# A change to a kernel

A Trainium2 kernel in raw Bass. Each change is traced through the code before it is run; then its result is given, and at the end why.

## The inputs

From the reference program:

~~~python
D_MODEL = 2048
BATCH = 1
SEQ = 256
DEPTH = 2
N_A_LAYERS = max(1, DEPTH // 2)
N_B_LAYERS = DEPTH - N_A_LAYERS
D_SGU = D_MODEL
SGU_CHUNK = 128
SGU_GROUPS = 16
SGU_GROUP_DIM = D_SGU // SGU_GROUPS
HEAD_DIM = 128
N_HEADS = D_MODEL // HEAD_DIM
MOBA_BLOCK = 256
MOBA_TOPK = 3
Q_CHUNK = 8
D_FF = -(-8 * D_MODEL // (3 * 256)) * 256
EPS = 1e-6
kernel_name = "yoco_sgu_moba_hybrid"
_drawn_inputs = setup_inputs
def setup_inputs(seed: int = 0) -> dict:
    key = jax.random.key(seed)
    ks = iter(jax.random.split(key, 32))
    f32 = jnp.float32
    nrm = lambda shape, scale: jax.random.normal(next(ks), shape, f32) * scale
    gain = lambda shape: 1.0 + 0.02 * jax.random.normal(next(ks), shape, f32)
    return {
        "x": jax.random.normal(next(ks), (BATCH, SEQ, D_MODEL), f32),
        "a_norm": gain((N_A_LAYERS, D_MODEL)),
        "a_w_in": nrm((N_A_LAYERS, D_MODEL, 2 * D_SGU), D_MODEL ** -0.5),
        "a_ln_g": gain((N_A_LAYERS, D_SGU)),
        "a_ln_b": nrm((N_A_LAYERS, D_SGU), 0.02),
        "a_w_s": nrm((N_A_LAYERS, SGU_GROUPS, SGU_CHUNK, SGU_CHUNK), SGU_CHUNK ** -0.5),
        "a_b_s": gain((N_A_LAYERS, SGU_GROUPS, SGU_CHUNK)),
        "a_w_out": nrm((N_A_LAYERS, D_SGU, D_MODEL), D_SGU ** -0.5),
        "kv_norm": gain((D_MODEL,)),
        "w_k": nrm((D_MODEL, D_MODEL), D_MODEL ** -0.5),
        "w_v": nrm((D_MODEL, D_MODEL), D_MODEL ** -0.5),
        "k_norm": gain((HEAD_DIM,)),
        "b_norm": gain((N_B_LAYERS, D_MODEL)),
        "b_w_q": nrm((N_B_LAYERS, D_MODEL, D_MODEL), D_MODEL ** -0.5),
        "b_q_norm": gain((N_B_LAYERS, HEAD_DIM)),
        "b_w_o": nrm((N_B_LAYERS, D_MODEL, D_MODEL), D_MODEL ** -0.5),
        "ffn_norm": gain((DEPTH, D_MODEL)),
        "ffn_w_gate": nrm((DEPTH, D_MODEL, D_FF), D_MODEL ** -0.5),
        "ffn_w_up": nrm((DEPTH, D_MODEL, D_FF), D_MODEL ** -0.5),
        "ffn_w_down": nrm((DEPTH, D_FF, D_MODEL), D_FF ** -0.5),
    }
def setup_inputs(seed=0):
    import zlib
    import numpy as np
    out = dict(_drawn_inputs(seed))
    spreads = {}
    factors = {'a_norm': 3.049,
     'a_ln_g': 7.11,
     'a_ln_b': 6.998,
     'a_b_s': 4.636,
     'kv_norm': 8.0,
     'k_norm': 8.0,
     'b_norm': 8.0,
     'b_q_norm': 8.0,
     'ffn_norm': 3.37}
    for name, (base, spread) in spreads.items():
        noise = np.random.default_rng([zlib.crc32(name.encode()), seed]).standard_normal(out[name].shape)
        drawn = base * np.exp(spread * noise) if base else spread * noise
        out[name] = __import__('jax').numpy.asarray(drawn.astype(out[name].dtype))
    for name, factor in factors.items():
        out[name] = (out[name] * factor).astype(out[name].dtype)
    return out
~~~

## The kernel

This version passes the check below. Parts that the changes do not touch are left out, as marked.

~~~python
from contextlib import ExitStack
import concourse.bass as bass
from concourse import mybir
F32 = mybir.dt.float32
F32R = mybir.dt.float32r
ACT = mybir.ActivationFunctionType
ALU = mybir.AluOpType
AX_X = mybir.AxisListType.X
P = 128
CH = 512
HG = 2
RAW = 4
RING = 4
EPS = 1e-6
# ... lines 15 to 18 left out
class Tally:
    def __init__(self, engine, sem):
        self.engine, self.sem = engine, sem
        self.base = self.n = self.per = 0
# ... lines 23 to 27 left out
    def wait(self):
        count = self.base + self.n
        self.engine.wait_ge(self.sem, count if self.i is None else self.i * self.per + count)
    def enter(self, i, per, first=0):
        self.base, self.n = self.base + self.n - first * per, 0
        self.i, self.per = i, per
    def leave(self, end):
        assert self.n == self.per, (self.n, self.per)
        self.base, self.n, self.i = self.base + self.per * end, 0, None
def yoco_kernel(nc, x, a_norm, a_w_in, a_ln_g, a_ln_b, a_w_s, a_b_s, a_w_out, kv_norm, w_k, w_v, k_norm,
                b_norm, b_w_q, b_q_norm, b_w_o, ffn_norm, ffn_w_gate, ffn_w_up, ffn_w_down, out):
    _, S, D = x.shape
    F = ffn_w_gate.shape[2]
    G = a_w_s.shape[1]
    TT = S // P
    KB = D // P
    FB = F // P
    NC = D // CH
    NF = F // CH
    HPC = CH // P
    assert TT == 2 and KB == 16 and NC == 4 and G == KB and HPC == 4 and k_norm.shape[0] == P
    assert a_w_s.shape[2] == P and NF == 11
    PARTS = ((0, 4), (4, 8), (8, 11))
# ... lines 51 to 53 left out
    def items(text):
        return [(w[0], int(w[1:])) for w in text.split()]
    def loads_of(text):
        return [items(w) for w in text.split(",")]
    ORDERS = {"first": items("g2 g3 g4 g5 u2 u3 g6 s0 g7 u4 u5 s1 u6 u7"),
              "chunk": items("g3 g4 g5 g6 s0 g7 u7 s1 u3 u4 s2 u5 u6"),
              "down 0": items("g2 g3 g4 g5 u2 u3 g6 g7 s0 u4 u5 s1 u6 u7"),
              "down 1": items("g2 g3 g4 g5 g6 g7 s0 u2 u3 u4 u5 s1 u6 u7"),
              "down middle": items("g2 g3 g4 g5 s0 u2 u3 s1 u4 u5")}
    LOADS = {"first": loads_of("g2 g3,g4 g5,u2 u3,g6 g7,s0,u4 u5,s1,u6 u7"),
             "chunk": loads_of("g3 g4,g5 g6,s0,g7 u7,s1,u3 u4,s2,u5 u6"),
# ... lines 65 to 70 stand in the diff
        return f"down {k[3]}"
    def order(k):
        return ORDERS[kind(k)]
    def loads(k):
        return LOADS[kind(k)]
    def pairs(k):
# ... lines 77 to 82 stand in the diff
    hg, n_pair, n_both = 3 * NC * KB // HG, 0, [0] * RAW
    for layer in range(2):
        reads = SLOT_READ[layer]
        reads += [("half group", hg - 6 + 2 * n) for n in range(RAW)]
        for p, (c0, c1) in enumerate(PARTS):
            blocks = [(layer, "chunk", c) for c in range(c0, c1)]
            if p in DOWN_PAIRS:
                blocks += [(layer, "down", p, half) for half in range(NC // 2)]
            else:
                blocks += [None, (layer, "down", p, "middle"), None]
            for k in blocks:
                if k is None:
                    DOWN_HG.setdefault((layer, p), []).append(hg)
                    DOWN_LOAD.setdefault((layer, p), []).append(len(reads) - RAW)
                    reads += [("half group", hg + 2 * g + 2) for g in range(c1 - c0)]
                    hg += 2 * (c1 - c0)
                    continue
                NUMBER[k] = len(NUMBER)
                if k[2] == 0 if k[1] == "chunk" else k[3] != 1:
                    FORMS[k] = len(FORMS) + 1
                PAIRS_BEFORE[k] = n_pair
                for item in order(k):
                    if item[0] == "s":
                        PAIR_OF[k, item[1]] = n_pair
# ... lines 107 to 112 stand in the diff
                    slot = len(reads) % RAW
                    n_both[slot] += len({m for m, _ in load}) > 1 or load[0][0] == "s"
                    for item in load:
# ... lines 116 to 121 stand in the diff
            hg_before["qkv"] = hg
            hg_before["wo"] = hg + 3 * NC * KB // HG
# ... lines 124 to 129 stand in the diff
               "h1": 5 * NC + NF, "out": 5 * NC + 2 * NF}
    WO_FIRST = [(c, g) for c in range(3) for g in range(3)] + [(c, 3) for c in range(3)]
    WO_BANK = (1, 2, 0, 1)
    WO_DONE = (20, 22, 24, 32)
    w_in_v = a_w_in[0, :, D:2 * D].rearrange("(k p) n -> p k n", p=P)
    w_in_u = a_w_in[0, :, 0:D].rearrange("(k p) n -> p k n", p=P)
# ... lines 136 to 142 left out
    w_o_k = b_w_o[0, :, :].rearrange("(k p) n -> p k n", p=P)
    x_tiles = x[0, :, :].rearrange("(t p) n -> p t n", p=P)
    out_tiles = out[0, :, :].rearrange("(t p) n -> p t n", p=P)
    with ExitStack() as ctx:
        def sb(name, shape, dt, scope=ctx):
            return scope.enter_context(nc.sbuf_tensor(name, shape, dt))
        def sem(name):
            return ctx.enter_context(nc.semaphore(name))
        sb("edge_low", [P, (-FIRST % LINE) // 4], F32)
        raw = sb("raw", [P, RAW, 2 * HG, CH], F32)
        w_hi = sb("w_hi", [P, RING, HG, CH], F32R)
        w_lo = sb("w_lo", [P, RING, HG, CH], F32R)
# ... lines 155 to 168 left out
        head_ss = sb("head_ss", [P, 2, TT, HPC], F32)
        head_rs = sb("head_rs", [P, 2, TT, HPC], F32)
# ... lines 171 to 214 left out
        acc_pair = [ctx.enter_context(nc.psum_tensor(f"acc{s}", [P, TT, CH], F32)) for s in range(3)]
        acc = [[acc_pair[s][:, t, :] for t in range(TT)] for s in range(3)]
        tr = [ctx.enter_context(nc.psum_tensor(f"tr{j}", [P, CH], F32)) for j in range(2)]
        x_banks = [None, acc[2], acc[1], tr]
        def x0_bank(kk):
            return (tr[0][:, 0:S], tr[1][:, 0:S], acc[1][0][:, 0:S], acc[1][0][:, S:2 * S])[kk]
# ... lines 221 to 226 stand in the diff
        lhs_hi = sem("lhs_hi")
        lhs_lo = sem("lhs_lo")
        res_saved = sem("res_saved")
        x_landed = [sem(f"x_landed{c}") for c in range(NC)]
        rows_landed, ws_landed, ln_landed = sem("rows_landed"), sem("ws_landed"), sem("ln_landed")
        a_row_landed, first_landed = sem("a_row_landed"), sem("first_landed")
# ... lines 233 to 245 left out
        s_landed = [sem(f"s_landed{n}") for n in range(RAW)]
        s_sums, s_cast, s_split, s_used = (sem(n) for n in ("s_sums", "s_cast", "s_split", "s_used"))
# ... lines 248 to 251 left out
        kq_raw, kq_squared, kq_ss, kq_rs = sem("kq_raw"), sem("kq_squared"), sem("kq_ss"), sem("kq_rs")
# ... lines 253 to 261 left out
        def _(sp):
            def load(slot, src, prev_hg):
                if prev_hg is not None:
                    sp.wait_ge(lo_split, prev_hg)
                sp.dma_start(raw[:, slot, :, :], src).then_inc(raw_landed[slot], 16)
            def load_unit(w, col, hg0):
                for j in range(KB // 4):
                    load(j, w[:, 4 * j:4 * j + 4, bass.ds(col, CH)], hg0 + 2 * j - 6)
            sp.dma_start(a_row[:, :], a_norm[0, :].rearrange("(k p) -> k p", p=P)).then_inc(a_row_landed, 16)
            def load_x(c):
                sp.dma_start(res[:, :, c * CH:(c + 1) * CH], x_tiles[:, :, c * CH:(c + 1) * CH])\
                    .then_inc(x_landed[c], 16)
            half = slice(0, CH // 2), slice(CH // 2, CH)
            sp.dma_start(res[:, :, half[0]], x_tiles[:, :, half[0]]).then_inc(x0_landed, 16)
            sp.dma_start(raw[:, 0, 0:HG, :], w_in_v[:, 0:HG, 0:CH]).then_inc(first_landed, 16)
            sp.dma_start(res[:, :, half[1]], x_tiles[:, :, half[1]]).then_inc(x_landed[0], 16)
            sp.dma_start(raw[:, 0, HG:2 * HG, :], w_in_v[:, HG:2 * HG, 0:CH]).then_inc(raw_landed[0], 16)
            load_x(1)
            sp.dma_start(raw[:, 1, 0:HG, :], w_in_v[:, 4:4 + HG, 0:CH]).then_inc(second_landed, 16)
            sp.dma_start(raw[:, 1, HG:2 * HG, :], w_in_v[:, 4 + HG:8, 0:CH]).then_inc(raw_landed[1], 16)
            for j in range(2, NC):
                load_x(j)
                load(j, w_in_v[:, 4 * j:4 * j + 4, 0:CH], None)
            with sp.Fori(1, NC) as i:
                load_unit(w_in_v, i * CH, i * 8)
            with sp.Fori(0, NC) as i:
                load_unit(w_in_u, i * CH, i * 8 + hg_before["u"])
            with sp.Fori(0, NC) as i:
# ... lines 290 to 296 stand in the diff
                    slot = n % RAW
                    m, q = load[0]
                    kb = slice(HG * q, HG * q + HG)
                    if m == "s":
                        sp.dma_start(raw[:, slot, 1:4:2, :], w_first[:, kb, :]).then_inc(s_landed[slot], 16)
                        sp.dma_start(raw[:, slot, 0:4:2, :], w_second[:, kb, :]).then_inc(raw_landed[slot], 16)
                    elif load[1][0] != m:
                        sp.dma_start(raw[:, slot, 0:HG, :], w_first[:, kb, :]).then_inc(s_landed[slot], 16)
                        sp.dma_start(raw[:, slot, HG:2 * HG, :], w_second[:, kb, :]).then_inc(raw_landed[slot], 16)
                    else:
                        w = w_first if m == "g" else w_second
                        sp.dma_start(raw[:, slot, :, :], w[:, HG * q:HG * q + 2 * HG, :]).then_inc(raw_landed[slot], 16)
                    n += 1
                return n
            def gate_up(layer, c, n):
                cols = slice(c * CH, (c + 1) * CH)
                return block_loads((layer, "chunk", c), w_gate_k[layer][:, :, cols], w_up_k[layer][:, :, cols], n)
            def down(layer, p, n):
                c0, c1 = PARTS[p]
                if p in DOWN_PAIRS:
                    for half in range(NC // 2):
                        w = [w_down_k[layer][:, 4 * c0:4 * c1, c * CH:(c + 1) * CH] for c in (2 * half, 2 * half + 1)]
                        n = block_loads((layer, "down", p, half), *w, n)
                    return n
                for c in (0, NC - 1):
                    for k in range(4 * c0, 4 * c1, 4):
                        slot_free(layer, n)
                        slot = n % RAW
                        sp.dma_start(raw[:, slot, :, :], w_down_k[layer][:, k:k + 4, c * CH:(c + 1) * CH])\
                            .then_inc(raw_landed[slot], 16)
                        n += 1
                    if c == 0:
                        w = [w_down_k[layer][:, 4 * c0:4 * c1, m * CH:(m + 1) * CH] for m in (1, 2)]
                        n = block_loads((layer, "down", p, "middle"), *w, n)
                return n
            def feed_forward(layer):
                n = RAW
                for p, (c0, c1) in enumerate(PARTS):
                    for c in range(c0, c1):
# ... lines 336 to 342 stand in the diff
            with sp.Fori(1, NC) as i:
                load_unit(w_v_k, i * CH, i * 24 + base)
# ... lines 345 to 352 stand in the diff
                sp.dma_start(out_tiles[:, :, c * CH:(c + 1) * CH], res[:, :, c * CH:(c + 1) * CH])\
                    .then_inc(stored, 16)
            for t in range(TT):
                if t == 0:
                    sp.wait_ge(tile_added, 1)
                else:
                    sp.wait_ge(staged, batches["out"])
                sp.dma_start(out_tiles[:, t, (NC - 1) * CH:NC * CH], res[:, t, (NC - 1) * CH:NC * CH])\
                    .then_inc(stored, 16)
            sp.wait_ge(stored, 16 * (NC + 1))
        @block.gpsimd
        def _(pool):
# ... lines 365 to 368 left out
            nc.gpsimd.affine_select(out=ident[:, :], in_=ident[:, :], compare_op=ALU.not_equal, fill=1.0,
                                    base=0, pattern=[[-1, P]], channel_multiplier=1).then_inc(ident_ready, 1)
            for n, v in enumerate((kv_norm, b_norm[0, :], ffn_norm[0, :], ffn_norm[1, :])):
# ... lines 372 to 375 left out
            def inverse_root(dst, src, scale, eps, done):
                step.inc(nc.gpsimd.tensor_scalar(dst, src, scale, eps, ALU.mult, ALU.add))
                step.wait()
                nc.gpsimd.tensor_tensor(dst, dst, power[:, 0:dst.shape[1]], ALU.pow).then_inc(done, 1)
            def norm(n):
                pool.wait_ge(ms_ready, n + 1)
                inverse_root(rstd[:, n, :], rstd[:, n, :], 1.0 / D, EPS, rstd_ready)
            norm(0)
            pool.dma_start(w_s_nat[:, :, :], a_w_s[0, :, :, :].rearrange("g t s -> t g s")).then_inc(ws_landed, 16)
            pool.dma_start(ln_gain[:, :], a_ln_g[0, :].partition_broadcast(P)).then_inc(ln_landed, 16)
            pool.dma_start(ln_bias[:, :], a_ln_b[0, :].partition_broadcast(P)).then_inc(ln_landed, 16)
            pool.wait_ge(ws_landed, 16)
            nc.gpsimd.affine_select(out=w_s_nat[:, :, :], in_=w_s_nat[:, :, :], compare_op=ALU.is_ge, fill=0.0,
                                    base=0, pattern=[[0, G], [-1, P]], channel_multiplier=1).then_inc(ws_masked, 1)
# ... lines 390 to 410 stand in the diff
            slot_n = [0] * RAW
            def split(m, j, slot_count=None, gain=None):
                raw_slot = j // 2 % RAW
                if isinstance(m, int) and m == 0:
                    first_split()
                    return
                if isinstance(m, int) and m == 2:
                    act.wait_ge(second_landed, 16)
                elif j % 2 == 0 or isinstance(m, int) and m in (1, 3):
                    act.wait_ge(raw_landed[raw_slot], slot_count)
                if not (isinstance(m, int) and m < RING):
                    act.wait_ge(w_used, m - (RING - 1))
                src = raw[:, raw_slot, (j % 2) * HG:(j % 2 + 1) * HG, :]
                dst = w_hi[:, j % RING, :, :]
                if gain is None:
                    nc.scalar.activation(dst, src, ACT.Copy).then_inc(hi_split, 1)
                    return
                for k in range(HG):
                    kb = HG * (j % (KB // HG)) + k
                    ins = nc.scalar.activation(dst[:, k, :], src[:, k, :], ACT.Copy,
                                               scale=gains[:, gain + kb:gain + kb + 1])
                ins.then_inc(hi_split, 1)
# ... lines 433 to 437 left out
            def landed(units, i=None, per=1, n=0):
                return [((slot_n[s] + n + 1) * 16) if i is None else i * (16 * per) + (slot_n[s] + n + 1) * 16
                        for s in range(RAW)]
            def advance(units):
                for s in range(RAW):
                    slot_n[s] += units
            def lhs_hi_part(b, hi, kb, gain=None, banks=tr):
                act.wait_ge(transposed, b + 1)
                for j in range(2):
                    if gain is None:
                        dst = hi[:, bass.ds(kb + 2 * j, 2), :].rearrange("p k s -> p (k s)")
                        ins = nc.scalar.activation(dst, banks[j][:, :], ACT.Copy)
                    else:
                        for k in range(2):
                            kk = kb + 2 * j + k
                            ins = nc.scalar.activation(hi[:, kk, :], banks[j][:, k * S:(k + 1) * S], ACT.Copy,
                                                       scale=gains[:, gain + kk:gain + kk + 1])
# ... lines 455 to 464 left out
            nc.scalar.activation(gains[:, 0:KB], acc[0][0][:, 0:KB], ACT.Copy).then_inc(gains_ready, 1)
            act.wait_ge(gains_ready, 1)
            def other_gains():
                act.wait_ge(rows_transposed, 2)
                nc.scalar.activation(gains[:, KB:6 * KB], acc[2][0][:, 0:5 * KB], ACT.Copy).then_inc(gains_ready, 1)
            def x0_hi_row(kk):
                act.wait_ge(x0_transposed if kk < 2 else transposed, 1)
                ins = nc.scalar.activation(a_hi[:, kk, :], x0_bank(kk), ACT.Copy,
                                           scale=gains[:, A_NORM + kk:A_NORM + kk + 1])
# ... lines 474 to 477 left out
            def first_split():
                for k in range(HG):
# ... lines 480 to 482 left out
                    nc.scalar.activation(w_hi[:, 0, k, :], raw[:, 0, k, :], ACT.Copy)\
                        .then_inc(first_hi if k < HG - 1 else hi_split, 1)
            def x_hi_part(c):
                lhs_hi_part(c, a_hi, HPC * c, A_NORM, x_banks[c])
            def read_v(c):
                act.wait_ge(w_used, hg_before["v"] + 8 * (c + 1))
# ... lines 489 to 516 left out
            def take_wsT():
                act.wait_ge(wsT_done, 1)
                for n, bank in enumerate((tr[0], tr[1], acc[2][0], acc[2][1])):
                    ins = nc.scalar.activation(w_sT[:, 4 * n:4 * n + 4, :].rearrange("p g s -> p (g s)"),
                                               bank[:, :], ACT.Copy)
                ins.then_inc(wsT_ready, 1)
            def read_u(c):
                act.wait_ge(w_used, hg_before["u"] + 8 * (c + 1))
                if c:
                    act.wait_ge(staged, c)
                for t in range(TT):
                    ins = nc.scalar.activation(u_nat[:, t, :], acc[c % 2][t][:, :],
                                               ACT.Gelu_apprx_tanh, scale=rstd[:, 0, t:t + 1])
                ins.then_inc(u_ready, 1)
            for c in range(NC):
# ... lines 532 to 534 left out
                unit(hg_before["u"] + 8 * c, landed(NC, n=c), hooks)
            advance(NC)
            for c in range(NC):
# ... lines 538 to 540 left out
                unit(hg_before["wout"] + 8 * c, landed(NC, n=c), hooks)
            advance(NC)
            def pair_hi(n, slot, both, count):
                act.wait_ge(s_landed[slot], 16 * both)
                act.wait_ge(raw_landed[slot], 16 * count)
                def part(k, operands, src):
                    if n:
                        act.wait_ge(s_used, n * 3 + (k - 2))
                    nc.scalar.activation(s_hi[:, operands, :], src, ACT.Copy).then_inc(s_cast, 1)
                part(0, slice(0, 3), raw[:, slot, 1:4, :])
                act.wait_ge(s_sums, n * 3 + 3)
                part(1, slice(5, 7), sums_b[:, 2:4, :])
                part(2, slice(3, 5), sums_b[:, 0:2, :])
# ... lines 554 to 561 stand in the diff
            def feed_forward(layer, norm, last_save, last_lhs):
                b0, b_end = batches[f"h{layer}"], batches["x2"]
                before = slot_n[0]
                def read_p1(k):
                    act.wait_ge(s_used, 3 * (LAST_PAIR[k] + 1))
                    nc.scalar.activation(sums_b[:, 0, :], acc[2][0][:, :], ACT.Copy).then_inc(p1_ready, 1)
                def silu(c):
                    act.wait_ge(gate_ready, NUMBER[layer, "chunk", c] + 1)
                    act.wait_ge(rstd_ready, norm + 1)
                    for t in range(TT):
                        ins = nc.scalar.activation(stage[:, t, :], stage[:, t, :], ACT.Silu, scale=rstd[:, norm, t:t + 1])
# ... lines 573 to 575 left out
                def block_hi(k, hooks):
                    for item in order(k):
                        slot, count = in_slot(LOAD_OF[k, item])
                        both = BOTH_OF[k, item]
                        if item[0] == "s":
                            pair_hi(PAIR_OF[k, item[1]], slot, both, before + count)
                        else:
                            load, = [w for w in loads(k) if item in w]
                            half = load.index(item)
                            if half == 0 and load[1][0] != item[0]:
                                plain_hi(HG_OF[k, item], slot, half, s_landed[slot], both)
                            else:
                                plain_hi(HG_OF[k, item], slot, half, raw_landed[slot], before + count)
                        for work in hooks.get(item, ()):
                            work()
                for p, (c0, c1) in enumerate(PARTS):
                    for c in range(c0, c1):
                        k = layer, "chunk", c
# ... lines 594 to 596 left out
                        elif c > c0:
                            hooks = {("g", 4): [lambda: read_p1((layer, "chunk", c - 1))], ("g", 5): [lambda: silu(c - 1)],
# ... lines 599 to 610 left out
                    def plain_columns(c, hooks):
                        for j in range(2 * (c1 - c0)):
                            slot, count = in_slot(DOWN_LOAD[layer, p][c > 0] + j // 2)
# ... lines 614 to 621 left out
                    first = {1: [lambda: read_p1(k)], 2: [lambda: silu(c1 - 1)], 3: [lambda: hidden_hi(c1 - 1, c0)]}
                    middle = {("g", 2): [lambda: forms_hi_part(FORMS[km], fh_hi)]}
# ... lines 624 to 633 left out
            base = hg_before["qkv"]
            def read_val(i):
                act.wait_ge(w_used, i * 24 + (base + 8))
                act.wait_ge(rstd_ready, 3)
                for t in range(TT):
                    ins = nc.scalar.activation(val[:, t, bass.ds(i * CH, CH)], acc[0][t][:, :], ACT.Copy,
                                               scale=rstd[:, 2, t:t + 1])
                ins.then_inc(val_ready, 1)
            def read_kq(i, n):
                act.wait_ge(w_used, i * 24 + (base + 16 + 8 * n))
                dst = (k_nat, q_nat)[n]
# ... lines 645 to 649 left out
                if n == 0:
                    if not isinstance(i, int):
                        act.wait_ge(kq_ss, i * 2)
                else:
                    act.wait_ge(kq_ss, i * 2 + 1)
# ... lines 655 to 657 left out
            def take_kqT(i, n):
                act.wait_ge(kq_transposed, i * 2 + (n + 1))
                dst = (kT, qT)[n]
# ... lines 661 to 675 left out
            def o_hi_part(i, h):
                act.wait_ge(pv_done, i * HPC + (h + 1))
                dst = o_hi[:, bass.ds(i * HPC + h, 1), :].rearrange("p k s -> p (k s)")
                nc.scalar.activation(dst, tr[1][:, 0:S], ACT.Copy).then_inc(o_hi_ready, 1)
# ... lines 680 to 718 left out
        def _(dve):
            step = Tally(dve, dve_step)
            def split(m, j, gain=None):
# ... lines 722 to 724 left out
                dve.wait_ge(hi_split, m + 1)
                src = raw[:, j // 2 % RAW, (j % 2) * HG:(j % 2 + 1) * HG, :]
                hi, lo = w_hi[:, j % RING, :, :].bitcast(F32), w_lo[:, j % RING, :, :]
                if gain is None:
                    nc.vector.tensor_tensor(lo, src, hi, ALU.subtract).then_inc(lo_split, 1)
# ... lines 730 to 735 left out
                ins.then_inc(lo_split, 1)
# ... lines 737 to 741 left out
            def lhs_lo_part(b, hi, lo, kb, gain=None, banks=tr):
                dve.wait_ge(lhs_hi, b + 1)
                for j in range(2):
                    if gain is None:
                        h = hi[:, bass.ds(kb + 2 * j, 2), :].rearrange("p k s -> p (k s)").bitcast(F32)
                        dst = lo[:, bass.ds(kb + 2 * j, 2), :].rearrange("p k s -> p (k s)")
# ... lines 748 to 767 left out
            def forms_end(n):
# ... lines 769 to 773 left out
                nc.vector.tensor_tensor(s4, a12, s2, ALU.add).then_inc(forms_ready, 1)
            def forms_lo_part(count, hi, lo):
                dve.wait_ge(forms_hi, count)
                nc.vector.tensor_tensor(lo[:, :, :], sums_b[:, 0:lo.shape[1], :], hi[:, :, :].bitcast(F32), ALU.subtract)\
                    .then_inc(forms_lo, 1)
            def add_residual(done, c, b, saved, in_place=False, bank=None, signal=staged, norm=None):
# ... lines 780 to 784 left out
                for t in range(TT):
                    old = res[:, t, c * CH:(c + 1) * CH]
                    from_ = acc[c % 2 if bank is None else bank][t]
                    dst = old if in_place else stage[:, t, :]
# ... lines 789 to 794 left out
            def total_squares(n, saved):
                dve.wait_ge(res_saved, saved)
                nc.vector.tensor_reduce(rstd[:, n, :], sums[:, n, :, :], AX_X, ALU.add).then_inc(ms_ready, 1)
# ... lines 798 to 848 left out
            def first_split():
                for k in range(HG):
                    x0_lo_row(k)
                    dve.wait_ge(first_hi if k < HG - 1 else hi_split, 1)
                    nc.vector.tensor_tensor(w_lo[:, 0, k, :], raw[:, 0, k, :], w_hi[:, 0, k, :].bitcast(F32),
                                            ALU.subtract).then_inc(first_lo if k < HG - 1 else lo_split, 1)
# ... lines 855 to 880 left out
            def pair_sums(n, slot, both, count):
                if n:
                    dve.wait_ge(s_split, n)
                dve.wait_ge(s_landed[slot], 16 * both)
                dve.wait_ge(raw_landed[slot], 16 * count)
                nc.vector.tensor_tensor(sums_b[:, 0:2, :], raw[:, slot, 0:1, :].to_broadcast([P, 2, CH]),
                                        raw[:, slot, 1:3, :], ALU.subtract).then_inc(s_sums, 1)
# ... lines 888 to 893 left out
            def plain_lo(m, slot, half):
                dve.wait_ge(hi_split, m + 1)
                nc.vector.tensor_tensor(w_lo[:, m % RING, :, :], raw[:, slot, half * HG:(half + 1) * HG, :],
                                        w_hi[:, m % RING, :, :].bitcast(F32), ALU.subtract).then_inc(lo_split, 1)
            def pair_lo(n, slot):
# ... lines 899 to 905 left out
                nc.vector.tensor_tensor(s_lo[:, 3:5, :], sums_b[:, 0:2, :], s_hi[:, 3:5, :].bitcast(F32), ALU.subtract)\
                    .then_inc(s_split, 1)
            def feed_forward(layer, norm, first_hooks):
                b0, b_end = batches[f"h{layer}"], batches["x2"]
                def bank_sums(k, batch):
                    p6, p7, p5 = acc[2][1], tr[1], tr[0]
                    dve.wait_ge(p1_ready, NUMBER[k] + 1)
# ... lines 913 to 919 left out
                    dve.wait_ge(gate_ready, NUMBER[k] + 1)
# ... lines 921 to 929 left out
                def hidden(c):
                    second_sums((layer, "chunk", c))
# ... lines 932 to 934 left out
                def add_columns(c, src, signal=part_added):
                    step.wait()
                    for t in range(TT):
                        old = res[:, t, c * CH:(c + 1) * CH]
                        ins = nc.vector.scalar_tensor_tensor(out=old, in0=src[:, t, :], scalar=rstd[:, norm, t:t + 1],
                                                             in1=old, op0=ALU.mult, op1=ALU.add)
                    ins.then_inc(signal, 1)
                def x2_columns(c, src):
# ... lines 943 to 945 left out
                    for t in range(TT):
                        ins = nc.vector.scalar_tensor_tensor(out=stage[:, t, :], in0=src[:, t, :], scalar=rstd[:, norm, t:t + 1],
                                                             in1=res[:, t, c * CH:(c + 1) * CH], op0=ALU.mult, op1=ALU.add)
                    ins.then_inc(staged, 1)
                def down_sums(p, half):
                    bank_sums((layer, "down", p, half), b0 + PARTS[p][1])
                def down_first(half):
                    add_columns(2 * half, stage)
                def down_second(p, half):
                    second_sums((layer, "down", p, half))
                    add_columns(2 * half + 1, sums_b[:, 1:3, :])
# ... lines 957 to 959 left out
                def sums(k, q, added=None):
                    if added is not None:
                        dve.wait_ge(part_added, added)
                    slot, count = in_slot(LOAD_OF[k, ("s", q)])
                    pair_sums(PAIR_OF[k, q], slot, BOTH_OF[k, ("s", q)], before + count)
                def block_lo(k, hooks):
                    for item in order(k):
# ... lines 967 to 973 stand in the diff
                            work()
                for p, (c0, c1) in enumerate(PARTS):
                    added = NC * ((len(PARTS) - 1) * layer + p)
                    for c in range(c0, c1):
                        k = layer, "chunk", c
                        if c == 0:
# ... lines 980 to 985 left out
                        else:
# ... lines 987 to 993 left out
                            else:
                                hooks[("g", 4)] = [lambda: down_sums(p - 1, 1)]
                                hooks[("g", 5)] = [lambda: down_second(p - 1, 1)]
                                hooks[("g", 6)] = [lambda: sums(k, 0, added - 1)]
                                hooks[("s", 0)] = [lambda: down_first(1)]
                        block_lo(k, hooks)
                    if p in DOWN_PAIRS:
                        k0, k1 = ((layer, "down", p, half) for half in range(2))
# ... lines 1002 to 1008 left out
                        block_lo(k1, {("g", 3): [lambda: down_sums(p, 0), lambda: down_first(0)], ("g", 5): [lambda: down_second(p, 0)],
                                      ("g", 7): [lambda: sums(k1, 0, added + 2)], ("u", 4): [lambda: sums(k1, 1)]})
                        continue
                    k = layer, "chunk", c1 - 1
                    def plain_columns(c, hooks):
                        for j in range(2 * (c1 - c0)):
                            slot, _ = in_slot(DOWN_LOAD[layer, p][c > 0] + j // 2)
# ... lines 1016 to 1026 left out
                    end = DOWN_HG[layer, p][0] + 2 * (c1 - c0)
                    first = {1: [lambda: gate_sums(c1 - 1)], 2: [lambda: hidden(c1 - 1)], 3: [lambda: hidden_lo(c1 - 1, c0)],
# ... lines 1029 to 1031 left out
                    middle = {("g", 2): [lambda: forms_lo_part(FORMS[km], fh_hi, fh_lo)],
# ... lines 1033 to 1057 left out
            base = hg_before["qkv"]
            last_x2 = batches["x2"] + NC - 1
            def square_sums(i, n):
                dve.wait_ge(kq_squared, i * 2 + (n + 1))
                nc.vector.tensor_reduce(head_ss[:, n, :, :], sq_nat[:, :, :, :], AX_X, ALU.add).then_inc(kq_ss, 1)
            def norm_heads(i, n):
                dve.wait_ge(kq_rs, i * 2 + (n + 1))
# ... lines 1065 to 1099 left out
            def qkv_body(i, first):
# ... lines 1101 to 1108 left out
                for n, gain in enumerate((KV_NORM, KV_NORM, B_NORM)):
                    unit(i * 24 + (base + 8 * n),
                         {j - 8 * n: f for j, f in hooks.items() if 8 * n <= j < 8 * n + 8}, gain=gain)
            qkv_body(0, True)
            dve.wait_ge(mask_ready, 2)
            with dve.Fori(1, NC) as i:
                step.enter(i, 2 * HPC, first=1)
# ... lines 1116 to 1118 left out
            def x3(c):
                return [lambda: add_residual(hg_before["wo"] + WO_DONE[c], c, batches["x3"] + c, 2 * NC + c, bank=WO_BANK[c])]
# ... lines 1121 to 1125 left out
            unit(hg_before["wo"], hooks, n=24)
            unit(hg_before["wo"] + 24, {2: x3_lo(0) + x3(1), 5: x3_lo(1) + x3(2), 7: x3_lo(2)})
# ... lines 1128 to 1131 left out
            for t in range(TT):
# ... lines 1133 to 1136 left out
                old = res[:, t, (NC - 1) * CH:NC * CH]
                nc.vector.scalar_tensor_tensor(out=old, in0=acc[2][t][:, :], scalar=rstd[:, 3, t:t + 1],
                                               in1=old, op0=ALU.mult, op1=ALU.add)\
                    .then_inc(tile_added if t == 0 else staged, 1)
        @block.tensor
        def _(pe):
# ... lines 1143 to 1149 stand in the diff
                        pe.wait_ge(x0_lo, k + 1)
                        pe.wait_ge(first_lo if k < HG - 1 else lo_split, 1)
                    for t in range(TT):
                        tok = slice(t * P, (t + 1) * P)
                        nc.tensor.matmul(acc[s][t][:, :], hi[:, kb, tok], w_hi[:, slot, k, :],
                                         start=kb == 0, stop=False)
                        nc.tensor.matmul(acc[s][t][:, :], hi[:, kb, tok], w_lo[:, slot, k, :],
                                         start=False, stop=False)
                        ins = nc.tensor.matmul(acc[s][t][:, :], lo[:, kb, tok], w_hi[:, slot, k, :],
# ... lines 1159 to 1165 stand in the diff
                        for k in range(HG):
                            kb = HG * (j + d) + k
                            slot = (j0 + d) % RING
                            nc.tensor.matmul(acc[s][t][:, :], h_hi[:, kb, tok], w_hi[:, slot, k, :],
                                             start=False, stop=False)
                            nc.tensor.matmul(acc[s][t][:, :], h_hi[:, kb, tok], w_lo[:, slot, k, :],
                                             start=False, stop=False)
                            ins = nc.tensor.matmul(acc[s][t][:, :], h_lo[:, kb, tok], w_hi[:, slot, k, :],
# ... lines 1174 to 1178 left out
            def unit(m0, hi, lo, s, hooks={}, lhs_waits={}, j0=0, n=KB // HG, n_all=None):
                for j in range(n):
                    if j in lhs_waits:
                        pe.wait_ge(lhs_lo, lhs_waits[j])
                    half_group(m0 + j, hi, lo, s, j, (j0 + j) % RING, n_all or n)
                    for work in hooks.get(j, ()):
                        work()
            def transpose_batch(b, src=None, banks=tr):
                if src is None:
                    pe.wait_ge(staged, b + 1 - NC)
                    pe.wait_ge(lhs_lo, b)
                for j in range(2):
                    for k in range(2):
                        for t in range(TT):
                            blk = slice((2 * j + k) * P, (2 * j + k + 1) * P)
                            from_ = stage[:, t, blk] if src is None else src[:, t, blk]
# ... lines 1195 to 1197 left out
            def keep_busy(n):
                for _ in range(n):
# ... lines 1200 to 1232 left out
            for n, bank in enumerate((tr[0], tr[1], acc[2][0], acc[2][1])):
# ... lines 1234 to 1249 left out
            for c in range(NC):
# ... lines 1251 to 1254 left out
                unit(hg_before["u"] + 8 * c, a_hi, a_lo, c % 2, gated_hooks(c - 1) if c else {})
            last = batches["gated"] + NC - 1
            pe.wait_ge(u_ready, NC - 1)
            unit(hg_before["wout"], g_hi, g_lo, 0, gated_hooks(NC - 1), {0: last, 6: last + 1})
            pe.wait_ge(u_ready, NC)
            unit(hg_before["wout"] + 8, g_hi, g_lo, 1, {3: [lambda: transpose_batch(batches["x1"])]})
            with pe.Fori(1, NC // 2) as i:
                for s in range(2):
                    pe.wait_ge(staged, i * 2 + (batches["x1"] - NC + s - 1))
                    unit(i * 16 + (hg_before["wout"] + 8 * s), g_hi, g_lo, s,
                         {3: [lambda s=s: transpose_batch(i * 2 + (batches["x1"] + s - 1))]})
            def products(bank, lhs, rhs_hi, rhs_lo, start, stop):
                hi, lo = lhs
                nc.tensor.matmul(bank[:, :], hi, rhs_hi, start=start, stop=False)
# ... lines 1269 to 1275 stand in the diff
                        tok = slice(t * P, (t + 1) * P)
                        ins = products(acc[s][t], (lhs_hi[:, kb, tok], lhs_lo[:, kb, tok]),
                                       w_hi[:, m % RING, k, :], w_lo[:, m % RING, k, :],
                                       start[t] and k == 0, stop and k == HG - 1)
                ins.then_inc(w_used, 1)
            def pair(n, operands, p, first, last, start_up, tr_read):
# ... lines 1282 to 1291 left out
                products(acc[2][0], block(e, 0), *b11, start=first, stop=last)
# ... lines 1293 to 1295 left out
                products(acc[2][1], form(s2), *t2, start=first, stop=last)
# ... lines 1297 to 1299 left out
                pe.wait_ge(s_split, n + 1)
                products(tr[0], form(s1), *t1, start=first, stop=last)
                products(tr[1], form(s3), *t3, start=first, stop=last).then_inc(s_used, 1)
            def feed_forward(layer):
                b0 = batches[f"h{layer}"]
                b_end = batches["x2" if layer == 0 else "out"]
                def block_products(k, operands, tr_read, waits, hooks):
                    begun = set()
                    for item in order(k):
                        m, q = item
                        for work in waits.get(item, ()):
# ... lines 1311 to 1323 left out
                for p, (c0, c1) in enumerate(PARTS):
                    added = NC * ((len(PARTS) - 1) * layer + p)
                    operands = a_hi, a_lo, f_hi, f_lo
                    for c in range(c0, c1):
# ... lines 1328 to 1335 left out
                        elif c > c0:
                            waits = {("g", 3): [lambda: pe.wait_ge(gate_ready, NUMBER[layer, "chunk", c - 1] + 1)],
                                     ("s", 0): [lambda: pe.wait_ge(staged, b0 + c - NC)]}
                            hooks = {("g", 4): [lambda: transpose_batch(b0 + c - 1)]}
                        else:
                            waits = {("g", 3): [lambda: pe.wait_ge(gate_ready, NUMBER[layer, "down", p - 1, 1] + 1)],
                                     ("s", 0): [lambda: pe.wait_ge(part_added, added - 1)]}
                        block_products(k, operands, b0 + c, waits, hooks)
                    k = layer, "chunk", c1 - 1
                    if p in DOWN_PAIRS:
                        operands = h_hi, h_lo, fh_hi, fh_lo
                        k0, k1 = ((layer, "down", p, half) for half in range(2))
                        block_products(k0, operands, b0 + c1, {
                            ("g", 2): [lambda: pe.wait_ge(gate_ready, NUMBER[k] + 1), lambda: pe.wait_ge(lhs_lo, b0 + c1 - 1)],
# ... lines 1350 to 1353 left out
                        block_products(k1, operands, None, {
                            ("g", 2): [lambda: pe.wait_ge(gate_ready, NUMBER[k0] + 1)],
                            ("s", 0): [lambda: pe.wait_ge(part_added, added + 2)]}, {})
                        continue
                    n = 2 * (c1 - c0)
                    first, last = DOWN_HG[layer, p]
                    km = layer, "down", p, "middle"
                    pe.wait_ge(gate_ready, NUMBER[k] + 1)
# ... lines 1362 to 1367 left out
                    pe.wait_ge(gate_ready, NUMBER[km] + 1)
# ... lines 1369 to 1417 left out
            base = hg_before["qkv"]
            def qkv_body(i, hooks, lhs_waits):
                for n in range(3):
# ... lines 1421 to 1427 left out
                    unit(i * 24 + (base + 8 * n), a_hi, a_lo, n,
                         {j - 8 * n: f for j, f in hooks.items() if 8 * n <= j < 8 * n + 8}, lhs_waits if n == 0 else {})
# ... lines 1430 to 1460 left out
def kernel(**inputs):
# ... lines 1462 to 1467 left out
    for name in _INS:
        a = _np.ascontiguousarray(inputs[name])
        arrays[f"in_{name}_dram"] = a
        args.append(nc.dram_tensor(f"in_{name}_dram", a.shape, _mybir.dt.from_np(a.dtype), kind="ExternalInput").ap())
    shape = tuple(inputs["x"].shape)
    args.append(nc.dram_tensor("out_0_dram", shape, _mybir.dt.float32, kind="ExternalOutput").ap())
# ... lines 1474 to 1476 left out
~~~

## The check

Each version is built for the chip and then run in the instruction-level simulator with its race detector on. The run must end, and the outputs must be finite and agree with the reference within bounds. A version can fail by a data race, a semaphore race, a deadlock, NaN or inf, wrong values, a read of memory that it has not written, or a refusal by the build. The simulator fills memory that was never written with NaN and refuses most reads of bytes that still belong to an earlier tile.

## Change 1, to the kernel above

~~~diff
--- before.py
+++ after.py
@@ -65,6 +65,7 @@
              "down 0": loads_of("g2 g3,g4 g5,u2 u3,g6 g7,s0,u4 u5,s1,u6 u7"),
              "down 1": loads_of("g2 g3,g4 g5,g6 g7,s0,u2 u3,u4 u5,s1,u6 u7"),
              "down middle": loads_of("g2 g3,g4 g5,s0,u2 u3,s1,u4 u5")}
+    ADDED = {"chunk": items("g5 g6"), "first": [], "down 0": [], "down 1": [], "down middle": []}
     def kind(k):
         if k[1] == "chunk":
             return "chunk" if k[2] else "first"
@@ -77,6 +78,7 @@
         return [q for m, q in order(k) if m == "s"]
     HG_OF, PAIR_OF, LOAD_OF, BOTH_OF, LAST_PAIR, END_OF, DOWN_HG, NUMBER = {}, {}, {}, {}, {}, {}, {}, {}
     PAIRS_BEFORE, DOWN_LOAD = {}, {}
+    ADDED_HG = []
     FORMS = {}
     SLOT_READ = {0: [], 1: []}
     hg_before = {"v": 0, "u": NC * KB // HG, "wout": 2 * NC * KB // HG}
@@ -107,6 +109,8 @@
                         n_pair += 1
                     else:
                         HG_OF[k, item] = hg
+                        if item in ADDED[kind(k)]:
+                            ADDED_HG.append(hg)
                         hg += 1
                 LAST_PAIR[k], END_OF[k] = n_pair - 1, hg
                 for load in loads(k):
@@ -116,6 +120,7 @@
                         LOAD_OF[k, item], BOTH_OF[k, item] = len(reads) - RAW, n_both[slot]
                     end = load[-1]
                     reads.append(("pair", PAIR_OF[k, end[1]] + 1) if end[0] == "s" else
+                                 ("added", HG_OF[k, end]) if end in ADDED[kind(k)] else
                                  ("half group", HG_OF[k, end] + 1))
         assert hg % RING == 0 and len(reads) % RAW == 0
         if layer == 0:
@@ -124,6 +129,13 @@
             hg = hg_before["wo"] + NC * KB // HG
     HG_END = hg
     LAYER_LOADS = len(SLOT_READ[0]) - RAW
+    def n_split(n):
+        return n - sum(1 for m in ADDED_HG if m < n)
+    def n_neg(m):
+        return ADDED_HG.index(m) + 1
+    def n_added(m):
+        return sum(1 for n in ADDED_HG if n <= m and n % RING == m % RING)
+    qkv_split = hg_before["qkv"] - n_split(hg_before["qkv"])
     def in_slot(load):
         return load % RAW, load // RAW + 1
     batches = {"x": 0, "gated": NC, "x1": 2 * NC, "h0": 3 * NC, "x2": 3 * NC + NF, "x3": 4 * NC + NF,
@@ -221,6 +233,7 @@
         raw_landed = [sem(f"raw_landed{s}") for s in range(RAW)]
         hi_split = sem("hi_split")
         lo_split = sem("lo_split")
+        neg_ready, lo_added = sem("neg_ready"), [sem(f"lo_added{n}") for n in range(RING)]
         w_used = sem("w_used")
         staged = sem("staged")
         transposed = sem("transposed")
@@ -290,7 +303,12 @@
                 load_unit(w_out_k, i * CH, i * 8 + hg_before["wout"])
             def slot_free(layer, n):
                 what, count = SLOT_READ[layer][n - RAW]
-                sp.wait_ge(s_split if what == "pair" else lo_split, count)
+                if what == "pair":
+                    sp.wait_ge(s_split, count)
+                elif what == "added":
+                    sp.wait_ge(lo_added[count % RING], 16 * n_added(count))
+                else:
+                    sp.wait_ge(lo_split, n_split(count))
             def block_loads(k, w_first, w_second, n):
                 for load in loads(k):
                     slot_free(k[0], n)
@@ -336,7 +354,7 @@
                         n = gate_up(layer, c, n)
                     n = down(layer, p, n)
             feed_forward(0)
-            base = hg_before["qkv"]
+            base = hg_before["qkv"] - qkv_split
             load_unit(w_v_k, 0, base)
             load_unit(w_k_k, 0, base + 8)
             load_unit(w_q_k, 0, base + 16)
@@ -345,8 +363,8 @@
                 load_unit(w_k_k, i * CH, i * 24 + (base + 8))
                 load_unit(w_q_k, i * CH, i * 24 + (base + 16))
             for n, (c, g) in enumerate(WO_FIRST):
-                load(n % RAW, w_o_k[:, 4 * g:4 * g + 4, c * CH:(c + 1) * CH], hg_before["wo"] + 2 * n - 6)
-            load_unit(w_o_k, (NC - 1) * CH, (NC - 1) * 8 + hg_before["wo"])
+                load(n % RAW, w_o_k[:, 4 * g:4 * g + 4, c * CH:(c + 1) * CH], hg_before["wo"] - qkv_split + 2 * n - 6)
+            load_unit(w_o_k, (NC - 1) * CH, (NC - 1) * 8 + hg_before["wo"] - qkv_split)
             feed_forward(1)
             for c in range(NC - 1):
                 sp.wait_ge(staged, batches["out"] + c + 1 - NC)
@@ -390,21 +408,34 @@
             pool.wait_ge(mv_ready, 1)
             inverse_root(ln_rstd[:, :], ln_mv[:, :, 1], 1.0, EPS, ln_rstd_ready)
             norm(1)
+            def head_norms(i):
+                for n, (scale, eps) in enumerate(((1.0 / P, EPS), (1.0, EPS * P))):
+                    pool.wait_ge(kq_ss, i * 2 + (n + 1))
+                    src = head_ss[:, n, :, :].rearrange("p t h -> p (t h)")
+                    dst = head_rs[:, n, :, :].rearrange("p t h -> p (t h)")
+                    inverse_root(dst, src, scale, eps, kq_rs)
+            def add_raw(layer):
+                for k in (k for k in NUMBER if k[0] == layer):
+                    for item in order(k):
+                        if item not in ADDED[kind(k)]:
+                            continue
+                        load, = [w for w in loads(k) if item in w]
+                        slot, _ = in_slot(LOAD_OF[k, item])
+                        m, half = HG_OF[k, item], load.index(item)
+                        pool.wait_ge(neg_ready, n_neg(m))
+                        pool.dma_start(w_lo[:, m % RING, :, :].bitcast(F32), raw[:, slot, half * HG:(half + 1) * HG, :],
+                                       accum_op=ALU.add).then_inc(lo_added[m % RING], 16)
+            add_raw(0)
             norm(2)
             step.inc(nc.gpsimd.memset(mask[:, :, :], 0.0))
             step.wait()
             for n in (0, 2):
                 nc.gpsimd.affine_select(out=mask[:, n, :], in_=mask[:, n, :], compare_op=ALU.is_ge, fill=NEG,
                                         base=0, pattern=[[-1, P]], channel_multiplier=1).then_inc(mask_ready, 1)
-            def head_norms(i):
-                for n, (scale, eps) in enumerate(((1.0 / P, EPS), (1.0, EPS * P))):
-                    pool.wait_ge(kq_ss, i * 2 + (n + 1))
-                    src = head_ss[:, n, :, :].rearrange("p t h -> p (t h)")
-                    dst = head_rs[:, n, :, :].rearrange("p t h -> p (t h)")
-                    inverse_root(dst, src, scale, eps, kq_rs)
             for i in range(NC):
                 head_norms(i)
             norm(3)
+            add_raw(1)
         @block.scalar
         def _(act):
             step = Tally(act, act_step)
@@ -554,8 +585,10 @@
             def plain_hi(m, slot, half, sem_landed, count):
                 act.wait_ge(sem_landed, 16 * count)
                 act.wait_ge(w_used, m - (RING - 1))
-                nc.scalar.activation(w_hi[:, m % RING, :, :], raw[:, slot, half * HG:(half + 1) * HG, :], ACT.Copy)\
-                    .then_inc(hi_split, 1)
+                src = raw[:, slot, half * HG:(half + 1) * HG, :]
+                nc.scalar.activation(w_hi[:, m % RING, :, :], src, ACT.Copy).then_inc(hi_split, 1)
+                if m in ADDED_HG:
+                    nc.scalar.activation(w_lo[:, m % RING, :, :], src, ACT.Copy, scale=-1.0).then_inc(neg_ready, 1)
             def forms_hi_part(n, dst):
                 act.wait_ge(forms_ready, n)
                 nc.scalar.activation(dst[:, :, :], sums_b[:, 0:dst.shape[1], :], ACT.Copy).then_inc(forms_hi, 1)
@@ -967,7 +1000,7 @@
                         slot, _ = in_slot(LOAD_OF[k, item])
                         if item[0] == "s":
                             pair_lo(PAIR_OF[k, item[1]], slot)
-                        else:
+                        elif item not in ADDED[kind(k)]:
                             load, = [w for w in loads(k) if item in w]
                             plain_lo(HG_OF[k, item], slot, load.index(item))
                         for work in hooks.get(item, ()):
@@ -1143,7 +1176,7 @@
             def half_group(m, hi, lo, s, j, slot, n):
                 first = isinstance(m, int) and m == 0
                 if not first:
-                    pe.wait_ge(lo_split, m + 1)
+                    pe.wait_ge(lo_split, n_split(m + 1) if isinstance(m, int) else m + 1)
                 for k in range(HG):
                     kb = HG * j + k
                     if first:
@@ -1159,7 +1192,7 @@
                                                start=False, stop=kb == HG * n - 1)
                 ins.then_inc(w_used, 1)
             def last_pair(m, s, j, j0):
-                pe.wait_ge(lo_split, m + 2)
+                pe.wait_ge(lo_split, n_split(m + 2))
                 for t in range(TT):
                     tok = slice(t * P, (t + 1) * P)
                     for d in range(2):
@@ -1269,7 +1302,10 @@
                 nc.tensor.matmul(bank[:, :], hi, rhs_lo, start=False, stop=False)
                 return nc.tensor.matmul(bank[:, :], lo, rhs_hi, start=False, stop=stop)
             def plain_group(m, lhs_hi, lhs_lo, q, s, start, stop):
-                pe.wait_ge(lo_split, m + 1)
+                if m in ADDED_HG:
+                    pe.wait_ge(lo_added[m % RING], 16 * n_added(m))
+                else:
+                    pe.wait_ge(lo_split, n_split(m + 1))
                 for k in range(HG):
                     kb = HG * q + k
                     for t in range(TT):
~~~

### Trace

1. Hunks in order.
 - `ADDED`: half groups g5 and g6 of each "chunk" block (c ≠ 0); no other kind.
 - `ADDED_HG` is created, then filled with their half-group numbers.
 - `reads` gets the kind ("added", m) when a load ends in one.
 - `n_split`, `n_neg`, `n_added`, `qkv_split` are defined.
 - Semaphores `neg_ready` and `lo_added[0..3]` appear.
 - `slot_free` gains a third case.
 - SP's `base` and the `wo` loads subtract `qkv_split`.
 - GpSimd gets `add_raw(0)` before `norm(2)` and `add_raw(1)` after `norm(3)`; `head_norms` moves up.
 - `plain_hi` also writes the negated `w_lo`.
 - DVE's `block_lo` skips the added items.
 - PE's `half_group`, `last_pair` and `plain_group` take new `lo_split` or `lo_added` counts.

2. Numbering. v, u and wout take 3·4·8 = 96 half groups. A "first" block has 12 plain items, "chunk" 10, "down 0" and "down 1" 12 each, "down middle" 8. The orders of "down 0/1" reach q = 7, which fits four-chunk parts, so parts 0 and 1 look like the `DOWN_PAIRS` (its definition is left out). Layer 0 then has 12 + 10·10 + 2·24 + (6+8+6) = 180, giving `hg_before["qkv"]` = 276, a multiple of 4. Ten chunk blocks give 20 added items, so `qkv_split` = 20. The value 20 does not depend on the inference about `DOWN_PAIRS`.

3. First trips. Block c=0 holds 96..107. Chunk 1 has g3=108, g4=109, g5=110, g6=111, so `ADDED_HG` begins 110, 111 (ring 2, 3). Chunk 2 starts at 118, so 120, 121 (ring 0, 1). `n_added(110)` = 1 and `n_added(111)` = 1, hence waits of 16; `n_split(112)` = 110. DVE increments `lo_split` once per non-added half group, so after g4 it stands at 110 and after g7 (m=112) at 111 = `n_split(113)`. The integer form agrees.

4. Who writes `w_lo` before PE reads it for m=110? ACT waits `w_used` ≥ 107, writes `w_hi[2]`, then `w_lo[2]` with `scale=-1.0`, incrementing `neg_ready`. GpSimd waits `neg_ready` ≥ `n_neg(110)` = 1, and the DMA adds raw. PE waits `lo_added[2]` ≥ 16. With w_lo = -hi, adding raw gives raw − hi, the value that DVE formed. The chain write, accumulate, read is ordered by semaphores. Accumulation issued from GpSimd with equal F32 views on both sides is the path that the Trainium skill's DMA page assigns to SWDGE.

5. Can two increments of one `lo_added[r]` meet one wait? The next added item in the same ring slot needs `w_used` past the earlier one through ACT's wait, and PE increments that only after the earlier full 16. They never overlap in flight.

6. Is raw freed early? The load "g5 g6" ends in g6, so `slot_free` waits only on g6's `lo_added`, not g5's. Does anything cover g5's read of the other half? Both DMAs use the GpSimd queue with the same 128-partition shape. The Trainium skill's DMA page states that within one queue of one SDMA engine a later descriptor's completion guarantees that an earlier one has finished reading; all 16 engines must post for g6. The descriptors carry the reads in question, so the hardware order is covered, though how the race detector treats it is not settled by the printed lines. This remains a possible fault only.

7. GpSimd order. `norm(1)` precedes `add_raw(0)`, `norm(2)` waits `ms_ready` ≥ 3, and `norm(3)` precedes `add_raw(1)`. Layer 0's feed-forward uses the norm before `norm(2)`, so no added item waits behind a later norm. `head_norms` only moves its definition; its calls stay between `norm(2)` and `norm(3)`. This closes.

8. SP after layer 0. `load(..., prev_hg)` waits on `lo_split`, now 20 lower per half group. `base = hg_before["qkv"] - qkv_split` = 256 carries the shift, also into the `Fori(1, NC)` form `i * 24 + base`. The loads for `wo` carry it too. SP agrees with DVE's count.

9. PE after layer 0. The changed line is `pe.wait_ge(lo_split, n_split(m + 1) if isinstance(m, int) else m + 1)`. For an integer m the shift is applied. For a register expression it is not. Where might m arrive as an expression? In wout, `with pe.Fori(1, NC // 2) as i` gives m between 96−16 and 95: no added item precedes, so m + 1 is right there whether m is an integer or an expression.

10. The second place is `qkv_body`: `unit(i * 24 + (base + 8 * n), a_hi, a_lo, n, ...)`, with PE's own `base = hg_before["qkv"]`, unchanged context with no subtraction. `unit` hands `m0 + j` to `half_group`. For i=0 passed as a Python integer, m=276 waits `n_split(277)` = 257, which DVE reaches. PE's call for i ≥ 1 is in lines left out. The other streams of the same loop are dynamic: SP's `sp.Fori(1, NC)`, DVE's `dve.Fori(1, NC)` around the qkv work, and ACT's test `isinstance(i, int)` in `read_kq`. PE's `i * 24 + (base + 8 * n)` has the same shape as theirs.

11. Taking i as a register, run i=1, n=0, j=0: m = 300 and PE waits `lo_split` ≥ 301. ACT's weight splits wait `w_used` ≥ m − 3; `w_used` stands at 300 once half groups 0..299 are used. ACT can therefore go no further than m=303, so `hi_split` stops at 304. DVE's split waits `hi_split` ≥ m + 1 and so stops after m=303, with `lo_split` = 304 − 20 = 284. PE needs 301. The missing 17 increments need `w_used` beyond 300, which only PE's own next half group supplies. PE, ACT and DVE wait on each other; SP then stalls behind `lo_split` as well. A later trip (i=3) would have the same gap of 20 against a ring lead of 4, so no timing hides it.

12. Other unshifted readers: `last_pair` and `plain_group` use `n_split`, with integer numbers. DVE's `plain_lo` and ACT's `plain_hi` count `hi_split` and `w_used`, which still advance once for each half group. These agree.

13. Ranking. The stall in step 11 occurs on every schedule if PE's loop is dynamic, as its expression form and the sibling engines indicate. The slot release in step 6 is merely possible and the hardware rule covers it. The forecast is a hang at the second trip of the qkv loop, with the left-out call on PE as the remaining doubt.

Verdict before the run: it deadlocks (chance of passing: 25 in 100).

### Result

The version passed the check. It also gave the right result on a Trainium2 chip.

## Why change 1 passed

A near version failed with a semaphore race:

~~~text
SemaphoreRace: Pool (I-994) increments semaphore 107:lo_added from 16 to 32 and is not ordered after PE (I-9314)'s wait for it >= 16, which can be met by Pool (I-992) (incremented it to 16) and also by this update: on hardware the wait may pass after either.
~~~

From that version to this one:

~~~diff
--- before.py
+++ after.py
@@ -132,6 +132,8 @@
     def n_split(n):
         return n - sum(1 for m in ADDED_HG if m < n)
+    def n_neg(m):
+        return ADDED_HG.index(m) + 1
     def n_added(m):
-        return ADDED_HG.index(m) + 1
+        return sum(1 for n in ADDED_HG if n <= m and n % RING == m % RING)
     qkv_split = hg_before["qkv"] - n_split(hg_before["qkv"])
     def in_slot(load):
@@ -232,5 +234,5 @@
         hi_split = sem("hi_split")
         lo_split = sem("lo_split")
-        neg_ready, lo_added = sem("neg_ready"), sem("lo_added")
+        neg_ready, lo_added = sem("neg_ready"), [sem(f"lo_added{n}") for n in range(RING)]
         w_used = sem("w_used")
         staged = sem("staged")
@@ -305,5 +307,5 @@
                     sp.wait_ge(s_split, count)
                 elif what == "added":
-                    sp.wait_ge(lo_added, 16 * n_added(count))
+                    sp.wait_ge(lo_added[count % RING], 16 * n_added(count))
                 else:
                     sp.wait_ge(lo_split, n_split(count))
@@ -421,7 +423,7 @@
                         slot, _ = in_slot(LOAD_OF[k, item])
                         m, half = HG_OF[k, item], load.index(item)
-                        pool.wait_ge(neg_ready, n_added(m))
+                        pool.wait_ge(neg_ready, n_neg(m))
                         pool.dma_start(w_lo[:, m % RING, :, :].bitcast(F32), raw[:, slot, half * HG:(half + 1) * HG, :],
-                                       accum_op=ALU.add).then_inc(lo_added, 16)
+                                       accum_op=ALU.add).then_inc(lo_added[m % RING], 16)
             add_raw(0)
             norm(2)
@@ -1302,5 +1304,5 @@
             def plain_group(m, lhs_hi, lhs_lo, q, s, start, stop):
                 if m in ADDED_HG:
-                    pe.wait_ge(lo_added, 16 * n_added(m))
+                    pe.wait_ge(lo_added[m % RING], 16 * n_added(m))
                 else:
                     pe.wait_ge(lo_split, n_split(m + 1))
~~~

The easiest place to break is two accumulates in flight at once. For g5 (m=110) and g6 (m=111), `pool.wait_ge(neg_ready, n_neg(m))` lets Pool issue both before PE has consumed either. In the near version both incremented the single `lo_added`. PE's wait for 16 could therefore be met by I-992 or also by I-994's update, which is exactly what the message names. The Trainium skill's DMA page gives the same rule for the chip: when two DMAs in flight share a semaphore, the later one's engine completions can fill the earlier one's count.

The passing lines are `[sem(f"lo_added{n}") for n in range(RING)]`, `.then_inc(lo_added[m % RING], 16)` and a per-slot `n_added`. Adjacent m fall in different slots. The next added half group in one slot needs ACT's `act.wait_ge(w_used, m - (RING - 1))`, so PE has already passed its earlier wait. SP's wait on the same semaphore is also ordered: 131, next after 111 in slot 3, needs a raw load that SP issues after that wait. `n_neg` keeps the global count for `neg_ready`.

PE's qkv counts must also have agreed. Likely m is an integer there, so `n_split(m + 1)` applies with the unshifted `base`.

The trace in hindsight. Step 10 went wrong, and steps 11 and 13 built on it. It took PE's qkv `i` to be a register because SP and DVE use `Fori` and because `i * 24 + (base + 8 * n)` looks alike, though no printed PE line makes that loop dynamic. Step 11's arithmetic is sound (PE needs 301, DVE stops at 284), but only under that assumption.

The printed code offered a consistent reading. PE's unshifted `base` fits `n_split(m + 1)` for integers, and in the printed wout `Fori` m stays below 96, before any added half group, so both branches give the same count there.

Step 5 found the right ordering, but only for PE; SP's wait was not examined.

Step 6's early-release doubt stands in the passing version too. The DMA page's rule that a later completion implies earlier reads are done covers it, for the same queue and the same 128-partition split. The run reported no race.

To carry over. When one semaphore counts DMAs that may be in flight together, check that each increment a wait does not count is ordered after that wait or after the increments that the wait counts. When an offset applies only to integer indices, establish from a printed loop that the index is a register before forecasting a hang.
